# A change to a kernel

A Trainium2 kernel in raw Bass. Each change is traced through the code before it is run; then its result is given, and at the end why.

## The inputs

From the reference program:

~~~python
D_MODEL = 1024
BATCH = 1
SEQ = 512
DEPTH = 1
CHUNK = 64
Q_BLOCK = 128
EPS = 1e-6
GLA_HEADS = 4
GLA_DK = D_MODEL // 2 // GLA_HEADS
GLA_DV = D_MODEL // GLA_HEADS
GLA_GATE_RANK = 16
GLA_GATE_TEMP = 16.0
DSA_HEADS = 8
DSA_HEAD_DIM = 128
IDX_HEADS = 8
IDX_DIM = 64
TOPK_MAX = 256
N_GROUPS = 4
EXPERTS_PER_GROUP = 8
N_EXPERTS = N_GROUPS * EXPERTS_PER_GROUP
TOP_K_EXPERTS = 2
EXPERT_HIDDEN = D_MODEL // 2
GLA_QK_W = GLA_HEADS * GLA_DK
GLA_V_W = GLA_HEADS * GLA_DV
DSA_W = DSA_HEADS * DSA_HEAD_DIM
IN_SPLITS = (GLA_QK_W, GLA_QK_W, GLA_V_W, GLA_GATE_RANK, GLA_V_W,
             DSA_W, DSA_W, DSA_W, IDX_HEADS * IDX_DIM, IDX_DIM, IDX_HEADS,
             D_MODEL, D_MODEL)
IN_WIDTH = sum(IN_SPLITS)
kernel_name = "hybrid_gla_dsa_hiermoe_block"
_drawn_inputs = setup_inputs
def setup_inputs(seed: int = 0) -> dict:
    key = jax.random.key(seed)
    ks = jax.random.split(key, 24)
    f32 = jnp.float32
    L, D, F = DEPTH, D_MODEL, EXPERT_HIDDEN
    def nrm(k, shape, scale):
        return jax.random.normal(k, shape, f32) * scale
    return {
        "x": nrm(ks[0], (BATCH, SEQ, D), 1.0),
        "norm1_g": 1.0 + nrm(ks[1], (L, D), 0.05),
        "w_in": nrm(ks[2], (L, D, IN_WIDTH), D ** -0.5),
        "gla_w_a2": nrm(ks[3], (L, GLA_GATE_RANK, GLA_QK_W), GLA_GATE_RANK ** -0.5),
        "gla_b_a": nrm(ks[4], (L, GLA_QK_W), 0.02),
        "gla_norm_g": 1.0 + nrm(ks[5], (L, GLA_DV), 0.05),
        "dsa_q_norm_g": 1.0 + nrm(ks[6], (L, DSA_HEAD_DIM), 0.05),
        "dsa_k_norm_g": 1.0 + nrm(ks[7], (L, DSA_HEAD_DIM), 0.05),
        "idx_k_ln_g": 1.0 + nrm(ks[8], (L, IDX_DIM), 0.05),
        "idx_k_ln_b": nrm(ks[9], (L, IDX_DIM), 0.02),
        "w_branch_gla": nrm(ks[10], (L, GLA_V_W, D), GLA_V_W ** -0.5),
        "w_branch_dsa": nrm(ks[11], (L, DSA_W, D), DSA_W ** -0.5),
        "w_out": nrm(ks[12], (L, D, D), D ** -0.5),
        "norm2_g": 1.0 + nrm(ks[13], (L, D), 0.05),
        "w_router_group": nrm(ks[14], (L, D, N_GROUPS), D ** -0.5),
        "b_router_group": nrm(ks[15], (L, N_GROUPS), 0.01),
        "w_router_expert": nrm(ks[16], (L, D, N_EXPERTS), D ** -0.5),
        "b_router_expert": nrm(ks[17], (L, N_EXPERTS), 0.01),
        "w_exp_gate": nrm(ks[18], (L, N_EXPERTS, D, F), D ** -0.5),
        "w_exp_up": nrm(ks[19], (L, N_EXPERTS, D, F), D ** -0.5),
        "w_exp_down": nrm(ks[20], (L, N_EXPERTS, F, D), F ** -0.5),
    }
def setup_inputs(seed=0):
    import zlib
    import numpy as np
    out = dict(_drawn_inputs(seed))
    spreads = {}
    factors = {'gla_b_a': 5.175,
     'dsa_q_norm_g': 3.841,
     'dsa_k_norm_g': 3.947,
     'idx_k_ln_b': 3.817,
     'b_router_group': 31.508,
     'b_router_expert': 5.509}
    for name, (base, spread) in spreads.items():
        noise = np.random.default_rng([zlib.crc32(name.encode()), seed]).standard_normal(out[name].shape)
        drawn = base * np.exp(spread * noise) if base else spread * noise
        out[name] = __import__('jax').numpy.asarray(drawn.astype(out[name].dtype))
    for name, factor in factors.items():
        out[name] = (out[name] * factor).astype(out[name].dtype)
    return out
~~~

## The kernel

This version passes the check below. Parts that the changes do not touch are left out, as marked.

~~~python
from contextlib import ExitStack
import numpy as np
import concourse.bass as bass
from concourse import mybir
ALU = mybir.AluOpType
ACT = mybir.ActivationFunctionType
F32 = mybir.dt.float32
F32R = mybir.dt.float32r
BF16 = mybir.dt.bfloat16
I32 = mybir.dt.int32
U32 = mybir.dt.uint32
AX = mybir.AxisListType.X
P = 128
# ... lines 14 to 32 left out
def encoder_block(nc, x, norm1_g, w_in, gla_w_a2, gla_b_a, gla_norm_g, dsa_q_norm_g, dsa_k_norm_g,
# ... lines 34 to 36 left out
    _, S, D = x.shape
# ... lines 38 to 50 left out
    T = S // P
    K = D // P
# ... lines 53 to 77 left out
    with ExitStack() as ctx:
# ... lines 79 to 100 left out
        bank = [ctx.enter_context(nc.psum_tensor(f"bank{i}", [P, 512], F32)) for i in range(8)]
# ... lines 102 to 126 left out
        xn = piece(10).rearrange("p (t d) -> p t d", t=T)
# ... lines 128 to 131 left out
        SMALL = ID + 32 + IH
        wsm = m2(0, K * SMALL).rearrange("p (k n) -> p k n", k=K)
        wsm_lo = piece_r(11, K * SMALL).rearrange("p (k n) -> p k n", k=K)
        wsm_hi = piece_r(11, K * SMALL, K * SMALL).rearrange("p (k n) -> p k n", k=K)
# ... lines 136 to 188 left out
        ident = sb("ident", [P, P])
        before = sb("before", [P, P], BF16)
# ... lines 191 to 250 left out
        names = """setup_done g1_loaded wsm_loaded small_loaded ms_ready xn_ready xT_ready hT_hi_ready hT_lo_ready
            wsm_hi_ready wsm_lo_ready whi_ready wlo_ready AT_hi_ready AT_lo_ready BT_hi_ready BT_lo_ready
# ... lines 253 to 289 left out
            i, off = at // 2, at % 2 * PAIR
            return (piece(i, words=PAIR, off=off) if kind == w_raw else piece_r(i, PAIR, off)).rearrange(
                "p (k n) -> p k n", k=K)[:, :, q % 2 * P:(q % 2 + 1) * P]
        def four_quarters(kind, b):
            return piece_r(pair_places(2 * b)[kind == w_hi] // 2).rearrange("p (q k n) -> p q k n", q=2, k=K)
        def freed_by(q):
            return q // 4 * 4 + 4 if q // 4 in TOKEN_BLOCKS else q + 1
        def loaded_at(q):
            if q < Q_P:
                return q % 8, q // 8 + 1
            return 4 + q % 4, Q_P // 8 + (q - Q_P) // 4 + 1
        loads_behind, user = [], {}
        for q in range(Q_END):
            place = (pair_places(q // 2)[0], q % 2)
            loads_behind.append(freed_by(user[place]) if place in user else 0)
            user[place] = q
        split_behind = list(loads_behind)
        split_behind[N_DV:N_DV + 4] = [N_DV - 2, N_DV - 2, N_DV - 1, N_DV - 1]
        split_behind[N_SA:N_SA + 2] = [N_DV + 4, N_DV + 4]
        LATER = tuple(range(1, T))
        ADMITTED = slice(P, S)
        def split_through(n):
            upto = n
            while upto < min(n + 4, Q_END - 1) and split_behind[upto + 1] <= n:
                upto += 1
            return upto
        SETUP_EPS, SETUP_WSM, SETUP_IDENT, SETUP_ALL, SETUP_TOKENS = 1, 2, 3, 4, 5
        KI_MEAN, KI_CEN, KI_SQ, KI_VAR = 1, 2, 3, 4
        TILES = 2 * T
        COMB_BANKS = (2, 3, 6)
        COPIED = {3: 0, TILES - 1: 4}
        ADDED = [j for j in range(TILES) if j not in COPIED]
        def last_added(j):
            return TILES * (PAIRS_E - 1) + ADDED.index(j) + 1
        LOTS = {R: 4, R + 1: 4, R + 2: 2, R + 3: 2, 2 * NE - 4: 2, 2 * NE - 3: 2, 2 * NE - 2: 2, 2 * NE - 1: 2}
        def wgu_loads(u):
            return 16 * sum(LOTS.get(v, 1) for v in range(u % R, u + 1, R))
        def wdn_loads(e):
            return 16 * (e // 3 + 3)
        def combined_in(e):
            p, q = divmod(e, 2)
            if p == 0:
                return [], [], []
            tiles = list(range(TILES * (p - 1), TILES * p))
            if p == PAIRS_E - 1:
                return ([], tiles[6:], []) if q else (tiles[:3], tiles[3:4], tiles[4:6])
            tiles = tiles[T * q:T * q + T]
            first = 2 if q else 0
            return tiles[:first], tiles[first:first + 1], tiles[first + 1:]
        assert NE % 3 == 2 and NE % 2 == 0
        UNITS = H * T
        SMALL_DMAS = 9
        def first_rows_T(k):
            return bank[2 + k % 6][:, k // 6 * P:(k // 6 + 1) * P]
        def index_units(n):
            u = 4 * (n - N_GQ - 1)
            return range(max(u, 0), min(max(u + 4, 0), (T - 1) * IH))
        GATE_PASSES = 3 * 2 * K
        early = [2] + [1] * UNITS + [0]
        late = [1] + [1 if u % 5 in (1, 3) else 0 for u in range(1, UNITS + 2)]
        first_pass = [0]
        for u in range(UNITS + 2):
            first_pass.append(min(first_pass[-1] + early[u] + late[u], GATE_PASSES))
        assert first_pass[-1] == GATE_PASSES
        def gate_tiles(u):
            return [p // 3 for p in range(first_pass[u], first_pass[u + 1]) if p % 3 == 2]
        block = ctx.enter_context(nc.Block())
        @block.sync
        def _(sp):
            def load_quarter(q, src):
                sp.dma_start(quarter(w_raw, q), src).then_inc(w_loaded[loaded_at(q)[0]], 16)
            for t in LATER:
                sp.dma_start(x_sb[:, t, :], xd[:, t, :]).then_inc(x_loaded[t], 16)
            sp.dma_start(x_sb[:, 0, :], xd[:, 0, :]).then_inc(x_loaded[0], 16)
            load_quarter(0, wind[:, :, O_IQ:O_IQ + P])
            with nc.allow_non_contiguous_dma(reason="a few narrow columns, once"):
                sp.dma_start(g1c[:, :], norm1_g[0].rearrange("(k p) -> p k", p=P)).then_inc(s["g1_loaded"], 16)
            load_quarter(1, wind[:, :, O_IQ + P:O_IQ + 2 * P])
            sp.wait_ge(s["setup_done"], SETUP_WSM)
            with nc.allow_non_contiguous_dma(reason="a few narrow columns, once"):
                sp.dma_start(wsm[:, :, 0:ID], wind[:, :, O_IK:O_IK + ID]).then_inc(s["wsm_loaded"], 16)
                sp.dma_start(wsm[:, :, ID:ID + RANK], wind[:, :, O_GA:O_GA + RANK]).then_inc(s["wsm_loaded"], 16)
                sp.dma_start(wsm[:, :, ID + 32:ID + 32 + IH], wind[:, :, O_IW:O_IW + IH]).then_inc(s["wsm_loaded"], 16)
            for q in range(2, 4):
                load_quarter(q, wind[:, :, O_IQ + q * P:O_IQ + (q + 1) * P])
            small = s["small_loaded"]
            with nc.allow_non_contiguous_dma(reason="a few narrow columns, once"):
                sp.dma_start(gqk[:, 0:1], dsa_q_norm_g.rearrange("a p -> p a")).then_inc(small, 16)
                sp.dma_start(gqk[:, 1:2], dsa_k_norm_g.rearrange("a p -> p a")).then_inc(small, 16)
                sp.dma_start(lngb[:, 0:1], idx_k_ln_g.rearrange("a p -> p a")).then_inc(small, 16)
                sp.dma_start(lngb[:, 1:2], idx_k_ln_b.rearrange("a p -> p a")).then_inc(small, 16)
                sp.dma_start(router_b[:, 0:G], b_router_group[0].partition_broadcast(P)).then_inc(small, 16)
                sp.dma_start(router_b[:, G:G + NE], b_router_expert[0].partition_broadcast(P)).then_inc(small, 16)
                sp.dma_start(g2c[:, :], norm2_g[0].rearrange("(k p) -> p k", p=P)).then_inc(small, 16)
                sp.dma_start(g2w[:, :], norm2_g[0].rearrange("(p k) -> p k", k=K)).then_inc(small, 16)
                sp.dma_start(wr[:, :, 0:G], w_router_group[0].rearrange("(k p) n -> p k n", p=P)).then_inc(small, 16)
            block_at = (O_IQ, O_GQ, O_GK, O_GV, O_GV + BLK, O_GR, O_GR + BLK, O_DQ, O_DQ + BLK, O_DK, O_DK + BLK,
                        O_DV, O_DV + BLK, O_SA, O_SA + BLK, O_SB, O_SB + BLK)
            def load_next(q):
                if loads_behind[q]:
                    sp.wait_ge(s["acc_ready"], loads_behind[q])
                if q in (N_DV + 2, N_DV + 3):
                    sp.wait_ge(s["o_ready"], T)
                if q in (N_SA, N_SA + 1):
# ... lines 394 to 428 left out
            def load(u, ks=CHUNKS[0]):
# ... lines 430 to 433 left out
                sp.dma_start(w_place[u % R][:, ks, :], src[u // 2][:, ks, :]).then_inc(wgu_loaded[u % R], 16)
            def load_both(e, ks, u):
                sp.dma_start(w_place[2 * e % R][:, ks, :], wgd[e][:, ks, :]).then_inc(wgu_loaded[u % R], 16)
                sp.dma_start(w_place[(2 * e + 1) % R][:, ks, :], wud[e][:, ks, :]).then_inc(wgu_loaded[u % R], 16)
# ... lines 438 to 508 left out
                        .then_inc(s["m_w"], 16)
            for j in ADDED:
                hf, t = divmod(j, T)
                sp.wait_ge(s["x_added"], last_added(j))
                sp.dma_start(outd[:, t, hf * BLK:(hf + 1) * BLK], x2[:, t, hf * BLK:(hf + 1) * BLK])\
                    .then_inc(s["out_stored"], 16)
            sp.wait_ge(s["out_stored"], 16 * TILES)
        @block.tensor
        def _(pe):
            mm, tr = nc.tensor.matmul, nc.tensor.transpose
            def begin(n):
                if n >= 2:
                    pe.wait_ge(acc_free[n % 2], n // 2)
            def feature_pass(n, i):
                if i == 0:
                    begin(n)
                    pe.wait_ge(s["whi_ready"], n + 1)
                if i == 2:
                    pe.wait_ge(s["wlo_ready"], n + 1)
                w, h = quarter(w_lo if i == 2 else w_hi, n), hT_lo if i == 1 else hT_hi
                cols = ADMITTED if n < N_GQ else slice(0, S)
                for k in range(K):
                    last = mm(bank[n % 2][:, cols], w[:, k, :], h[:, k, cols],
                              start=(i == 0 and k == 0), stop=(i == 2 and k == K - 1))
                if i == 2:
                    last.then_inc(s["acc_ready"], 1)
            def feature_tile(n):
                for i in range(3):
                    feature_pass(n, i)
            def token_tile(n):
                begin(n)
                b, t = divmod(n, 4)
                pe.wait_ge(s["whi_ready"], 4 * b + 4)
                hi, lo = four_quarters(w_hi, b), four_quarters(w_lo, b)
                for h, w in ((hT_hi, hi), (hT_lo, hi), (hT_hi, lo)):
                    if w is lo:
                        pe.wait_ge(s["wlo_ready"], 4 * b + 4)
                    for k in range(K):
                        last = mm(bank[n % 2][:, :], h[:, k, t * P:(t + 1) * P], w[:, :, k, :],
                                  start=(w is hi and h is hT_hi and k == 0), stop=(w is lo and k == K - 1))
                last.then_inc(s["acc_ready"], 1)
            pe.wait_ge(s["setup_done"], SETUP_IDENT)
            for i, t in enumerate(LATER):
                pe.wait_ge(s["xn_ready"], i + 1)
                for k in range(K):
                    last = tr(bank[k][:, t * P:(t + 1) * P], xn[:, t, k * P:(k + 1) * P], ident[:, :])
                    if t == T - 1:
                        last.then_inc(s["xT_ready"], 1)
            pe.wait_ge(s["whi_ready"], 1)
# ... lines 558 to 563 stand in the diff
                    pe.wait_ge(s["hT_lo_ready"], 1)
                first_tile(w_hi, hT_hi, k)
                if k == K - 2:
                    pe.wait_ge(s["wlo_ready"], 1)
                    for j in range(K - 2):
# ... lines 569 to 581 stand in the diff
            pe.wait_ge(s["hT_lo_ready"], 2 * K)
            for w, h in ((wsm_hi, hT_hi), (wsm_lo, hT_hi), (wsm_hi, hT_lo)):
                for k in range(K):
                    last = mm(bank[6][0:SMALL, :], w[:, k, :], h[:, k, :],
                              start=(w is wsm_hi and h is hT_hi and k == 0), stop=(h is hT_lo and k == K - 1))
            last.then_inc(s["small_ready"], 1)
            for c in range(2, 4):
                feature_tile(N_IQ + c)
                if c == 2:
                    pe.wait_ge(s["ki_evicted"], 1)
                    mm(bank[7][0:ID, :], mean_i[:, :], ki_raw[0:ID, :], start=True, stop=True)\
                        .then_inc(s["ki_norm_step"], 1)
                if c == 3:
                    pe.wait_ge(s["small_evicted"], 1)
                    pe.wait_ge(s["ki_norm_step"], KI_SQ)
                    mm(bank[6][0:ID, :], mean_i[:, :], ki_sq[0:ID, :], start=True, stop=True)\
                        .then_inc(s["ki_norm_step"], 1)
                    pe.wait_ge(s["ki_norm_step"], KI_CEN)
                    for t in range(T):
                        last = tr(bank[7][:, t * IH:(t + 1) * IH], wiT[0:IH, t * P:(t + 1) * P], ident[0:IH, 0:IH])
                    last.then_inc(s["wi_ps"], 1)
            def index_logits(u):
                i, h = u // IH + 1, u % IH
                n, half = (i + 1) * P, slice(h % 2 * ID, h % 2 * ID + ID)
                if u >= 4:
                    pe.wait_ge(s["relu_ready"], u - 3)
                mm(bank[2 + u % 4][:, 0:n], qiT[half, h // 2, i * P:(i + 1) * P], kiT[half, 0:n],
                   start=True, stop=True).then_inc(s["idx_logit_ready"], 1)
            for n in range(N_GQ, N_GV):
                (feature_tile if n < N_GK else token_tile)(n)
                if n == N_GQ + 1:
                    for i in range(2):
                        pe.wait_ge(acc_free[i], (N_IQ + 4) // 2)
                    pe.wait_ge(s["kiT_ready"], 1)
                for u in index_units(n):
                    index_logits(u)
            def gate_product(t):
                mm(bank[2][:, :], gate_in[0:GATE_ROWS, t * P:(t + 1) * P], gate_w[0:GATE_ROWS, :],
                   start=True, stop=True).then_inc(s["a_ready"], 1)
            for n in range(N_GV, N_GR):
                token_tile(n)
                t = n - N_GV - 1
                if t == -1:
                    pe.wait_ge(s["relu_ready"], (T - 1) * IH)
                    pe.wait_ge(s["small_w_ready"], 2)
                    pe.wait_ge(s["small_evicted"], 1)
                    gate_product(0)
                elif t < T:
                    if t + 1 < T:
# ... lines 631 to 676 left out
            def out_transposes(t, hf):
# ... lines 678 to 680 left out
                for k in range(4):
                    last = tr(bank[7][:, k * P:(k + 1) * P], gr[:, t, (4 * hf + k) * P:(4 * hf + k + 1) * P],
                              ident[:, :])
# ... lines 684 to 708 left out
            def prob_transposes(u):
# ... lines 710 to 712 left out
                for j in range(u % T + 1):
                    last = tr(bank[4 + u % 2][:, j * P:(j + 1) * P], prob[u % 3][:, j * P:(j + 1) * P], ident[:, :])
# ... lines 715 to 778 left out
            def x2_transposes(t, hf):
# ... lines 780 to 782 left out
                for k in range(4):
                    last = tr(bank[hf][:, k * P:(k + 1) * P], x2[:, t, (4 * hf + k) * P:(4 * hf + k + 1) * P],
                              ident[:, :])
# ... lines 786 to 814 left out
            def out_pass(n, i, ks):
# ... lines 816 to 822 left out
                for k in ks:
# ... lines 824 to 856 left out
            def first_rows(t, ks=range(K)):
# ... lines 858 to 861 left out
                if t == 0:
                    pe.wait_ge(s["x2_ready"], 2 * T if K - 1 in ks else T + 1)
                for k in ks:
# ... lines 865 to 896 left out
            def gather_transposes(b, done, ks=range(K)):
                for k in ks:
                    last = tr(bank[4 + k // 4 * 3][:, k % 4 * P:(k % 4 + 1) * P],
                              xg[b].rearrange("p (q k) -> p k q", k=K)[:, k, :], ident[:, :])
                if K - 1 in ks:
# ... lines 902 to 912 left out
            def hidden_transposes(done):
                for c in range(2):
                    last = tr(bank[5][:, c * P:(c + 1) * P], hid.rearrange("p (q c) -> p c q", c=2)[:, c, :], ident[:, :])
# ... lines 916 to 936 left out
            def combine_last():
                p = PAIRS_E - 1
                pe.wait_ge(s["x_added"], TILES * p)
                for j, b in COPIED.items():
                    hf, t = divmod(j, T)
                    mm(bank[b][:, :], ident[:, :], x2[:, t, hf * BLK:(hf + 1) * BLK], start=True, stop=False)
# ... lines 943 to 963 left out
            def next_rows(p, ks=range(K)):
                pe.wait_ge(s["he_ready"], 2 * p)
                pe.wait_ge(xg_loaded[p % 2], 16 * ((p + 1) // 2))
                gather_transposes(p % 2, s["xg_T"], ks)
# ... lines 968 to 1000 left out
                with pe.Fori(0, n_more) as t:
                    pe.wait_ge(s["m_xg"], t * 16 + 16)
                    gather_transposes(0, s["xg_T"])
                    pe.wait_ge(s["m_w"], t * 48 + 48)
                    pe.wait_ge(s["he_ready"], t + (NE + 1))
                    gate_up(bank[0], both_of(0)[0], 0, s["gu_ready"])
                    pe.wait_ge(s["hid_ready"], t + (NE + 1))
                    hidden_transposes(s["hidT_ps"])
                    pe.wait_ge(s["hidT_ready"], t + (NE + 1))
                    down(bank[1], [wdn[0][:, h] for h in range(2)], 0, s["y_ready"])
                    pe.wait_ge(s["y_lo_ready"], t * 2 + (2 * NE + 2))
                    pe.wait_ge(s["m_pick"], t * 2 + 2)
                    for j in range(TILES):
                        hf, i = divmod(j, T)
                        if j >= 3:
                            pe.wait_ge(s["m_added"], t * TILES + (j - 2))
                        combine_tile(bank[COMB_BANKS[j % 3]][:, :], m_pick[hf], y_hi[0][hf], y_lo[0][hf], i, s["m_comb"])
                    pe.wait_ge(s["m_added"], t * TILES + TILES)
            combine_last()
        @block.scalar
        def _(act):
            A = nc.scalar.activation
            act.wait_ge(s["setup_done"], SETUP_EPS)
            A(orr[:, 0:1], eps[:, 0:1], ACT.Sqrt)
            def square_rows(i, t):
                act.wait_ge(x_loaded[t], 16)
                A(xn[:, t, :], x_sb[:, t, :], ACT.Square, scale=float(D) ** -0.5,
                  accum_out=ms[:, t:t + 1]).then_inc(s["ms_ready"], 1)
            def root_rows(i, t):
                act.wait_ge(s["ms_ready"], i + 1)
                A(ms[:, t:t + 1], ms[:, t:t + 1], ACT.Sqrt, bias=eps[:, 0:1]).then_inc(s["rs_ready"], 1)
            for i, t in enumerate((*LATER, 0)):
                square_rows(i, t)
                root_rows(i, t)
            done = [1]
            def split_hi(upto):
                while done[0] <= min(upto, Q_END - 1):
                    q = done[0]
                    act.wait_ge(w_loaded[loaded_at(q)[0]], 16 * loaded_at(q)[1])
                    if q == N_DV:
                        act.wait_ge(s["kv_ready"], 2 * T)
                    A(quarter(w_hi, q), quarter(w_raw, q), ACT.Copy).then_inc(s["whi_ready"], 1)
                    done[0] += 1
            def before_tile(n):
                split_hi(split_through(n))
            act.wait_ge(s["g1_loaded"], 16)
            for k in range(K):
                act.wait_ge(s["xT_ready"], k + 1)
                A(hT_hi[:, k, ADMITTED], bank[k][:, ADMITTED], ACT.Copy, scale=g1c[:, k:k + 1])\
# ... lines 1050 to 1063 stand in the diff
                n = N_IQ + c
                before_tile(n)
                act.wait_ge(s["acc_ready"], n + 1)
                A(qiT[:, c, ADMITTED], bank[n % 2][:, ADMITTED], ACT.Copy).then_inc(acc_free[n % 2], 1)
                if c == 2:
                    act.wait_ge(s["ki_norm_step"], KI_CEN)
                    A(ki_sq[0:ID, :], ki_cen[0:ID, :], ACT.Square).then_inc(s["ki_norm_step"], 1)
                if c == 3:
                    act.wait_ge(s["ki_norm_step"], KI_VAR)
                    A(ki_raw[0:ID, :], bank[6][0:ID, :], ACT.Sqrt, bias=eps[0:ID, 0:1]).then_inc(s["ki_std_ready"], 1)
            def evict_tokens(n, first, dst, func=ACT.Copy):
                half, t = divmod(n - first, T)
                act.wait_ge(s["acc_ready"], n + 1)
                A(dst[:, t, half * BLK:(half + 1) * BLK], bank[n % 2][:, :], func).then_inc(acc_free[n % 2], 1)
            for n in range(N_GQ, N_GV):
                before_tile(n)
                if n < N_GK:
                    act.wait_ge(s["acc_ready"], n + 1)
                    A(gqT[:, n - N_GQ, :], bank[n % 2][:, :], ACT.Copy, scale=float(DK) ** -0.5)\
                        .then_inc(acc_free[n % 2], 1)
                else:
                    evict_tokens(n, N_GK, gk)
                for u in index_units(n):
                    w = (u // IH + 2) * P
                    act.wait_ge(s["idx_logit_ready"], u + 1)
                    if u >= 2:
                        act.wait_ge(s["relu_used"], u - 1)
                    A(relu[u % 2][:, 0:w], bank[2 + u % 4][:, 0:w], ACT.Relu).then_inc(s["relu_ready"], 1)
            def gate_log(t):
                act.wait_ge(s["a_abs"], t + 1)
                A(g_log, g_abs, ACT.Exp).then_inc(s["act_s"], 1)
                act.wait_ge(s["act_s"], t + 1)
                A(g_abs, g_log, ACT.Ln, bias=one[:, 0:1]).then_inc(s["a_exp"], 1)
            for n in range(N_GV, N_GR):
                before_tile(n)
                evict_tokens(n, N_GV, gv)
                t = n - N_GV - 1
                if t == -1:
                    gate_log(0)
                elif t < T:
                    act.wait_ge(s["suf_ready"], t + 1)
                    A(g_kd, bank[3][:, :], ACT.Exp).then_inc(s["kd_ready"], 1)
                    act.wait_ge(s["ind_ready"], t + 1)
                    A(decay[:, :, 2 * t:2 * t + 2], bank[4][:, 0:2 * GH].rearrange("p (h c) -> p h c", h=GH),
                      ACT.Exp).then_inc(s["decay_ready"], 1)
                    if t + 1 < T:
                        gate_log(t + 1)
            for n in range(N_GR, N_Q):
                before_tile(n)
# ... lines 1113 to 1118 left out
            def evict_out(t, hf):
                act.wait_ge(s["oT_ready"], 2 * t + hf + 1)
                A(AT[:, 4 * hf:4 * hf + 4, t * P:(t + 1) * P],
                  bank[7][:, :].rearrange("p (k t) -> p k t", k=4), ACT.Copy).then_inc(s["AT_ready"], 1)
            for j in range(2 * H):
# ... lines 1124 to 1130 left out
                A(sq_hi[j % 2], sq[j % 2], ACT.Copy).then_inc(s["qk_sq_ready"], 1)
# ... lines 1132 to 1158 left out
            def hi_of(dst, src, k, done_):
                A(dst[:, k], src[:, k], ACT.Copy).then_inc(s[done_], 1)
            act.wait_ge(s["AT_ready"], 2 * T)
            for u in range(UNITS + 2):
# ... lines 1163 to 1167 left out
                if u >= 2:
# ... lines 1169 to 1173 left out
                    A(probT[v % 3][:, 0:n], bank[4 + v % 2][:, 0:n], ACT.Copy).then_inc(s["pT_evicted"], 1)
                    if v % T == 0 and v >= T:
                        act.wait_ge(s["av_done"], v)
                        h = v // T - 1
                        A(BT[:, h, :], bank[6 + h % 2][:, :], ACT.Copy).then_inc(s["BT_ready"], 1)
# ... lines 1179 to 1186 left out
            A(BT[:, H - 1, :], bank[6 + (H - 1) % 2][:, :], ACT.Copy).then_inc(s["BT_ready"], 1)
# ... lines 1188 to 1214 left out
            def evict_x2T(t, hf):
                act.wait_ge(s["x2T_ps"], T * hf + t + 1)
                A(x2T[:, 4 * hf:4 * hf + 4, t * P:(t + 1) * P],
                  bank[hf][:, :].rearrange("p (k t) -> p k t", k=4), ACT.Copy).then_inc(s["x2T_ready"], 1)
# ... lines 1219 to 1234 left out
            def high_parts(onto, b, q, done):
                for hf in range(2):
                    half = (hf + q) % 2
                    rows = slice(half * WIDE, (half + 1) * WIDE)
                    A(y_hi[b][hf][rows, :], onto[rows, :], ACT.Copy).then_inc(done, 1)
# ... lines 1240 to 1243 left out
            for e in range(NE):
# ... lines 1245 to 1248 left out
                A(hidT, bank[5][:, 0:HALF].rearrange("p (c h s) -> p c h s", c=2, h=2), ACT.Copy)\
                    .then_inc(s["hidT_ready"], 1)
                if e in (0, NE - 2):
                    silu(e + 1)
                act.wait_ge(s["y_ready"], e + 1)
                if p >= 2:
                    act.wait_ge(s["comb_ps"], TILES * (p - 1))
                high_parts(y_bank(e), p % 2, q, s["y_hi_ready"])
            n_more = act.value_load(own_i[0:1, MORE:MORE + 1], min_val=0, max_val=MORE)
            with act.If(n_more > 0):
                act.wait_ge(s["comb_ps"], TILES * (PAIRS_E - 1))
                with act.Fori(0, n_more) as t:
                    act.wait_ge(s["m_xg"], t * 16 + 16)
                    A(m_scratch[0:WIDE, :], xg[0][0:WIDE, :], ACT.Square, scale=float(D) ** -0.5,
                      accum_out=m_ms[0:WIDE, :]).then_inc(s["m_sq"], 1)
                    act.wait_ge(s["m_sq"], t + 1)
                    A(m_ms[0:WIDE, :], m_ms[0:WIDE, :], ACT.Sqrt, bias=eps[0:WIDE, 0:1]).then_inc(s["m_root"], 1)
                    act.wait_ge(s["gu_ready"], t + (NE + 1))
                    act.wait_ge(s["m_rs"], t * 3 + 3)
                    A(silu_g, gate_half(0), ACT.Silu, scale=m_sc[:, 0:1]).then_inc(s["silu_ready"], 1)
                    act.wait_ge(s["hidT_ps"], t + (NE + 1))
                    A(hidT, bank[5][:, 0:HALF].rearrange("p (c h s) -> p c h s", c=2, h=2), ACT.Copy)\
                        .then_inc(s["hidT_ready"], 1)
                    act.wait_ge(s["y_ready"], t + (NE + 1))
                    high_parts(bank[1], 0, 0, s["y_hi_ready"])
            for i, (j, b) in enumerate(COPIED.items()):
                hf, t = divmod(j, T)
                act.wait_ge(s["comb_ps"], TILES * (PAIRS_E - 1) + j + 1)
                A(x2[:, t, hf * BLK:(hf + 1) * BLK], bank[b][:, :], ACT.Copy).then_inc(s["act_s"], 1)
                act.wait_ge(s["act_s"], 2 * T + i + 1)
                act.dma_start(outd[:, t, hf * BLK:(hf + 1) * BLK], x2[:, t, hf * BLK:(hf + 1) * BLK])\
                    .then_inc(s["out_stored"], 16)
            act.wait_ge(s["out_stored"], 16 * TILES)
        @block.vector
        def _(dve):
            V = nc.vector
            st = Steps(dve, s["dve_s"])
            st.did(V.memset(gate_in[0:GATE_LO, :].bitcast(F32), 1.0))
            st.did(V.memset(gate_in[GATE_LO:GATE_HI_AGAIN, :].bitcast(F32), 0.0))
            st.did(V.memset(gate_in[GATE_HI_AGAIN:GATE_ROWS, :].bitcast(F32), 1.0))
            def norm_rows(i, t):
                dve.wait_ge(s["rs_ready"], i + 1)
                st.did(V.reciprocal(rs[:, t:t + 1], ms[:, t:t + 1]))
                st.settle()
                V.tensor_scalar(xn[:, t, :], x_sb[:, t, :], rs[:, t:t + 1], None, ALU.mult).then_inc(s["xn_ready"], 1)
            def lo_of_rows(n, k, cols, picture):
                dve.wait_ge(s["hT_hi_ready"], n + k + 1)
                V.scalar_tensor_tensor(hT_lo[:, k, cols], picture, g1c[:, k:k + 1],
                                       hT_hi[:, k, cols].bitcast(F32), ALU.mult, ALU.subtract)\
# ... lines 1298 to 1307 stand in the diff
            V.tensor_tensor(wsm_lo, wsm, wsm_hi.bitcast(F32), ALU.subtract).then_inc(s["wsm_lo_ready"], 1)
            dve.wait_ge(s["small_ready"], 1)
            V.tensor_copy(ki_raw[0:ID, :], bank[6][0:ID, :]).then_inc(s["ki_evicted"], 1)
            V.tensor_copy(gate_in[GATE_HI:GATE_HI + RANK, :], bank[6][ID:ID + RANK, :])
            st.did(V.tensor_copy(gate_in[GATE_HI_AGAIN:GATE_HI_AGAIN + RANK, :], bank[6][ID:ID + RANK, :]))
            st.settle()
            V.tensor_tensor(gate_in[GATE_LO:GATE_LO + RANK, :], bank[6][ID:ID + RANK, :],
                            gate_in[GATE_HI_AGAIN:GATE_HI_AGAIN + RANK, :].bitcast(F32), ALU.subtract)
            V.tensor_scalar(wiT[0:IH, :], bank[6][ID + 32:ID + 32 + IH, :], float(ID) ** -0.5 * float(IH) ** -0.5,
                            None, ALU.mult).then_inc(s["small_evicted"], 1)
            dve.wait_ge(s["ki_evicted"], 1)
            dve.wait_ge(s["ki_norm_step"], KI_MEAN)
            V.tensor_tensor(ki_cen[0:ID, :], ki_raw[0:ID, :], bank[7][0:ID, :], ALU.subtract)\
                .then_inc(s["ki_norm_step"], 1)
            dve.wait_ge(s["ki_std_ready"], 1)
            st.did(V.reciprocal(ki_raw[0:ID, :], ki_raw[0:ID, :]))
            st.settle()
            dve.wait_ge(s["ki_norm_step"], KI_CEN)
            st.did(V.scalar_tensor_tensor(kiT[0:ID, :], ki_cen[0:ID, :], lngb[:, 0:1], ki_raw[0:ID, :],
                                          ALU.mult, ALU.mult))
            st.settle()
            st.did(V.tensor_scalar(kiT[0:ID, :], kiT[0:ID, :], lngb[:, 1:2], None, ALU.add))
            st.settle()
            V.tensor_copy(kiT[ID:2 * ID, :], kiT[0:ID, :]).then_inc(s["kiT_ready"], 1)
            dve.wait_ge(s["wi_ps"], 1)
            V.tensor_copy(wi[:, :, :], bank[7][:, 0:T * IH].rearrange("p (t h) -> p t h", t=T))\
                .then_inc(s["wi_ready"], 1)
            dve.wait_ge(s["wi_ready"], 1)
            u = 0
            for i in range(1, T):
                n = (i + 1) * P
                for h in range(IH):
                    dve.wait_ge(s["relu_ready"], u + 1)
                    if h == 0:
                        V.tensor_scalar(bias[i][:, :], relu[u % 2][:, 0:n], wi[:, i, 0:1], None, ALU.mult)\
                            .then_inc(s["relu_used"], 1)
                    else:
                        dve.wait_ge(s["relu_used"], u)
                        V.scalar_tensor_tensor(bias[i][:, :], relu[u % 2][:, 0:n], wi[:, i, h:h + 1],
                                               bias[i][:, :], ALU.mult, ALU.add).then_inc(s["relu_used"], 1)
                    u += 1
                dve.wait_ge(s["relu_used"], u)
                st.did(V.memset(bias[i][0:CHUNK, n - CHUNK:n], NEG))
            st.settle()
            ROUNDS = TOPK // 8
            rounds = [0]
            def topk_round():
                if rounds[0] < ROUNDS:
                    rounds[0] += 1
# ... lines 1357 to 1731 left out
                    V.scalar_tensor_tensor(hid, up_half(0), m_sc[:, 1:2], silu_g,
                                           ALU.mult, ALU.mult).then_inc(s["hid_ready"], 1)
                    for hf in range(2):
                        dve.wait_ge(s["y_hi_ready"], t * 2 + (2 * NE + hf + 1))
                        low_part(bank[1], 0, 0, hf, s["y_lo_ready"])
                    for j in range(TILES):
                        dve.wait_ge(s["m_comb"], t * TILES + (j + 1))
                        add_tile(j, bank[COMB_BANKS[j % 3]][:, :]).then_inc(s["m_added"], 1)
                    dve.wait_ge(s["m_added"], t * TILES + TILES)
            for j in ADDED:
                dve.wait_ge(s["comb_ps"], TILES * (PAIRS_E - 1) + j + 1)
                dve.wait_ge(s["x_added"], TILES * (PAIRS_E - 1))
                add_tile(j, bank[COMB_BANKS[ADDED.index(j) % 3]][:, :]).then_inc(s["x_added"], 1)
        @block.gpsimd
        def _(pool):
            Q = nc.gpsimd
            st = Steps(pool, s["pool_s"])
            def step(instruction):
                st.did(instruction)
                st.settle()
            Q.memset(eps[:, :], EPS).then_inc(s["setup_done"], 1)
            Q.memset(wsm[:, :, :], 0.0).then_inc(s["setup_done"], 1)
            pool.wait_ge(s["setup_done"], SETUP_WSM)
            def ones_where(tile, value, *selects):
                step(Q.memset(tile, value))
                for base, cm, pattern in selects:
                    step(Q.affine_select(out=tile, in_=tile, compare_op=ALU.is_ge, fill=0.0, base=base,
                                           pattern=pattern, channel_multiplier=cm))
            ones_where(ident[:, :], 1.0, (0, 1, [[-1, P]]), (0, -1, [[1, P]]))
            pool.engine_nop().then_inc(s["setup_done"], 1)
            ones_where(mean_m[:, :].bitcast(F32), 1.0 / HD)
            ones_where(mean_i[:, :], 1.0 / ID)
            ones_where(one[:, :], 1.0)
            ones_where(ones_b[:, :], 1.0)
            ones_where(before[:, :], 1.0, (-1, -1, [[1, P]]))
            inv = 1.0 / GATE_TEMP
            ones_where(suffix[:, :], inv, (-1, 1, [[-1, P]]))
            step(Q.memset(suffix[CHUNK:P, 0:CHUNK], 0.0))
            ones_where(chunk_of[:, 0:1], inv, (CHUNK - 1, -1, [[0, 1]]))
            ones_where(chunk_of[:, 1:2], inv, (-CHUNK, 1, [[0, 1]]))
            step(Q.memset(no_token[:, :, 0], S))
            step(Q.memset(no_token[:, :, 1], 0))
            step(Q.memset(row_more[:, 0:1], S))
            step(Q.memset(row_more[:, 1:2], 0))
            step(Q.memset(bias0[:, :], 0.0))
            Q.memset(bias0[0:CHUNK, CHUNK:P], NEG).then_inc(s["bias_ready"], 1)
            def split_lo(first, end):
                for q in range(first, end):
                    pool.wait_ge(s["whi_ready"], q + 1)
# ... lines 1781 to 1786 stand in the diff
                step(Q.iota(entry[:, k, :, 0], pattern=[[P, T]], base=0, channel_multiplier=1))
            step(Q.iota(tok_less[:, :], pattern=[[P, T]], base=-S, channel_multiplier=1,
                          allow_small_or_imprecise_dtypes=True))
            step(Q.memset(slot_no[:, SLOTS:WIDE], -1.0))
            step(Q.iota(slot_no[:, 0:SLOTS], pattern=[[1, SLOTS]], base=0, channel_multiplier=0,
                          allow_small_or_imprecise_dtypes=True))
            step(Q.iota(eio[:, :], pattern=[[1, NE]], base=0, channel_multiplier=0,
                          allow_small_or_imprecise_dtypes=True))
            step(Q.iota(gio[:, :].rearrange("p (g e) -> p g e", g=G), pattern=[[1, G], [0, EPG]], base=0,
                          channel_multiplier=0, allow_small_or_imprecise_dtypes=True))
# ... lines 1797 to 1808 stand in the diff
                .then_inc(s["small_w_ready"], 1)
            pool.wait_ge(s["xn_ready"], T)
            pool.dma_start(wa2[0:RANK, :], gla_w_a2[0]).then_inc(s["gla_loaded"], 16)
            pool.dma_start(wa2[RANK:RANK + 1, :], gla_b_a).then_inc(s["gla_loaded"], 16)
            pool.dma_start(gnorm[:, :], gla_norm_g[0].partition_broadcast(P)).then_inc(s["gla_loaded"], 16)
            lo_end = split_through(N_Q - 1) + 1
            split_lo(3, N_GK)
            step(Q.memset(gate_w[0:GATE_ROWS, :].bitcast(F32), 0.0))
            pool.wait_ge(s["gla_loaded"], 48)
            st.did(Q.tensor_copy(gate_w[GATE_HI:GATE_HI + RANK + 1, :], wa2[0:RANK + 1, :]))
            st.settle()
            st.did(Q.tensor_copy(gate_w[GATE_LO:GATE_LO + RANK + 1, :], wa2[0:RANK + 1, :]))
            st.settle()
            Q.tensor_tensor(gate_w[GATE_HI_AGAIN:GATE_HI_AGAIN + RANK + 1, :], wa2[0:RANK + 1, :],
                            gate_w[GATE_HI:GATE_HI + RANK + 1, :].bitcast(F32), ALU.subtract)\
                .then_inc(s["small_w_ready"], 1)
            pool.wait_ge(s["small_w_ready"], 2)
            split_lo(N_GK, lo_end)
            for j in range(2 * H):
                split_lo(lo_end, split_through(N_Q + j) + 1)
                lo_end = split_through(N_Q + j) + 1
                pool.wait_ge(s["qk_sq_ready"], 2 * j + 2)
                Q.tensor_tensor(sq_lo[j % 2], sq[j % 2], sq_hi[j % 2].bitcast(F32), ALU.subtract)\
                    .then_inc(s["qk_sq_lo_ready"], 1)
            split_lo(lo_end, N_SA + 2)
            pool.wait_ge(s["o_normed"], T)
            Q.iota(tok_iota, pattern=[[1, S]], base=0, channel_multiplier=0,
                   allow_small_or_imprecise_dtypes=True).then_inc(s["setup_done"], 1)
            def head_lo(which, k):
                src, lo, hi = (AT, AT_lo, AT_hi) if which == "AT" else (BT, BT_lo, BT_hi)
                pool.wait_ge(s[which + "_hi_ready"], k + 1)
                Q.tensor_tensor(lo[:, k, :], src[:, k, :], hi[:, k, :].bitcast(F32), ALU.subtract)\
                    .then_inc(s[which + "_lo_ready"], 1)
            split = N_SA + 2
            for u in range(UNITS + 2):
                for n in gate_tiles(u):
                    split_lo(split, N_SA + n + 4)
                    split = N_SA + n + 4
                if u >= T and u % T == 0:
                    head_lo("AT", u // T - 1)
                if u > T and u % T == 2 and u // T - 1 < H - 1:
                    head_lo("BT", u // T - 1)
            head_lo("BT", H - 1)
            split_lo(split, Q_P + 4)
            split_lo(Q_P + 4, Q_END)
            pool.wait_ge(wout_lo_ready[0], K)
            for k in range(K):
                pool.wait_ge(s["wout_hi_ready"], K + k + 1)
                Q.tensor_tensor(wout_lo[1][:, k, :], wout_sb[1][:, k, :], wout_hi[1][:, k, :].bitcast(F32),
# ... lines 1858 to 1926 left out
~~~

## The check

Each version is built for the chip and then run in the instruction-level simulator with its race detector on. The run must end, and the outputs must be finite and agree with the reference within bounds. A version can fail by a data race, a semaphore race, a deadlock, NaN or inf, wrong values, a read of memory that it has not written, or a refusal by the build. The simulator fills memory that was never written with NaN and refuses most reads of bytes that still belong to an earlier tile.

## Change 1, to the kernel above

~~~diff
--- before.py
+++ after.py
@@ -558,6 +558,10 @@
             def first_tile(w, h, k):
                 return mm(bank[0][:, ADMITTED], quarter(w, 0)[:, k, :], h[:, k, ADMITTED],
                           start=(w is w_hi and h is hT_hi and k == 0), stop=(w is w_lo and k == K - 1))
+            def first_rows_up(ks):
+                for k in ks:
+                    last = tr(first_rows_T(k), xn[:, 0, k * P:(k + 1) * P], ident[:, :])
+                return last
             for k in range(K):
                 pe.wait_ge(s["hT_hi_ready"], k + 1)
                 if k == 0:
@@ -569,13 +573,14 @@
                         first_tile(w_lo, hT_hi, j)
                 pe.wait_ge(s["hT_lo_ready"], k + 1)
                 first_tile(w_hi, hT_lo, k)
+                if k == 5:
+                    pe.wait_ge(s["xn_ready"], T)
+                    first_rows_up(range(4))
+            last = first_rows_up(range(4, K))
+            last.then_inc(s["xT_ready"], 1)
             for k in range(K - 2, K):
                 last = first_tile(w_lo, hT_hi, k)
             last.then_inc(s["acc_ready"], 1)
-            pe.wait_ge(s["xn_ready"], T)
-            for k in range(K):
-                last = tr(first_rows_T(k), xn[:, 0, k * P:(k + 1) * P], ident[:, :])
-            last.then_inc(s["xT_ready"], 1)
             feature_tile(N_IQ + 1)
             pe.wait_ge(s["setup_done"], SETUP_ALL)
             pe.wait_ge(s["wsm_lo_ready"], 1)
@@ -1050,14 +1055,14 @@
                     .then_inc(s["hT_hi_ready"], 1)
             act.wait_ge(s["whi_ready"], 1)
             split_hi(1)
-            act.wait_ge(s["wsm_loaded"], 48)
-            A(wsm_hi, wsm, ACT.Copy).then_inc(s["wsm_hi_ready"], 1)
             act.wait_ge(s["xT_ready"], K + 1)
             for k in range(K):
                 if k >= 6:
                     act.wait_ge(s["hT_lo_ready"], K + k - 5)
                 A(hT_hi[:, k, 0:P], first_rows_T(k), ACT.Copy, scale=g1c[:, k:k + 1])\
                     .then_inc(s["hT_hi_ready"], 1)
+            act.wait_ge(s["wsm_loaded"], 48)
+            A(wsm_hi, wsm, ACT.Copy).then_inc(s["wsm_hi_ready"], 1)
             act.wait_ge(s["setup_done"], SETUP_ALL)
             split_hi(2)
             for c in range(4):
@@ -1298,10 +1303,10 @@
                     .then_inc(s["hT_lo_ready"], 1)
             for i, t in enumerate(LATER):
                 norm_rows(i, t)
+            norm_rows(T - 1, 0)
             dve.wait_ge(s["g1_loaded"], 16)
             for k in range(K):
                 lo_of_rows(0, k, ADMITTED, bank[k][:, ADMITTED])
-            norm_rows(T - 1, 0)
             for k in range(K):
                 lo_of_rows(K, k, slice(0, P), first_rows_T(k))
             dve.wait_ge(s["wsm_hi_ready"], 1)
@@ -1781,6 +1786,7 @@
                     Q.tensor_tensor(quarter(w_lo, q), quarter(w_raw, q), quarter(w_hi, q).bitcast(F32),
                                     ALU.subtract).then_inc(s["wlo_ready"], 1)
             pool.wait_ge(w_loaded[0], 16)
+            pool.wait_ge(s["xn_ready"], T)
             Q.tensor_copy(quarter(w_hi, 0), quarter(w_raw, 0)).then_inc(s["whi_ready"], 1)
             split_lo(0, 1)
             for k in range(TOP_E):
@@ -1797,12 +1803,13 @@
             step(Q.iota(tio[:, :], pattern=[[1, MORE]], base=0, channel_multiplier=0,
                           allow_small_or_imprecise_dtypes=True))
             pool.engine_nop().then_inc(s["setup_done"], 1)
+            split_lo(1, 2)
             tab = row_token.rearrange("(p n) a -> p (n a)", p=SLOTS)
             pool.dma_start(tab, no_token[0:SLOTS].rearrange("p n a -> p (n a)")).then_inc(s["table_zero"], 16)
             with nc.allow_non_contiguous_dma(reason="the routers' columns"):
                 pool.dma_start(wr[:, :, G:G + NE], w_router_expert[0].rearrange("(k p) n -> p k n", p=P))\
                     .then_inc(s["wr_loaded"], 16)
-            split_lo(1, 3)
+            split_lo(2, 3)
             pool.wait_ge(s["wr_loaded"], 16)
             pool.wait_ge(s["small_loaded"], 16 * SMALL_DMAS)
             Q.tensor_tensor(wr[:, :, :], wr[:, :, :], g2c[:, :].unsqueeze(2).to_broadcast([P, K, G + NE]), ALU.mult)\
~~~

### Trace

1. The hunks in order.
 - PE: adds `first_rows_up(ks)`, transposing `xn[:, 0, ...]` into `first_rows_T(k)`, which is `bank[2 + k % 6]`.
 - PE: four transposes move inside the first-tile loop at k = 5, behind `xn_ready >= T`. The other four follow the loop and carry the ninth `xT_ready` increment. The old block after `acc_ready` goes.
 - ACT: the `wsm_loaded` wait and the `wsm_hi` copy move behind the loop over the first 128 token rows.
 - DVE: `norm_rows(T - 1, 0)` moves ahead of the `lo_of_rows(0, ...)` loop.
 - Pool: an `xn_ready >= T` wait is put before the copy of quarter 0 into `w_hi`.
 - Pool: `split_lo(1, 3)` becomes `split_lo(1, 2)` after the `setup_done` nop, and `split_lo(2, 3)` at the old place.

2. Sizes: S = 512 and D = 1024, so T = 4, K = 8, LATER = (1, 2, 3), ADMITTED = 128:512. `first_rows_T`: k = 0..5 gives banks 2..7, columns 0:128; k = 6 and 7 give banks 2 and 3, columns 128:256. The LATER transposes filled columns 128:512 of banks 0..7.

3. Do the four early transposes overwrite rows still to be read, or meet a reader in a bank? They write banks 2, 3, 4, 5. Ahead of them in trip k = 5 stands `pe.wait_ge(s["hT_lo_ready"], k + 1)`, that is 6. DVE increments that semaphore once per `lo_of_rows(0, k, ...)`, in order, so DVE has finished banks 0..5. Each of those waited `hT_hi_ready` at k + 1, so ACT has finished reading banks 0..5 too. ACT and DVE can now touch only banks 6 and 7 in this phase. The Trainium skill's PSUM page makes two engines in one bank and quadrant a collision; here the banks are disjoint.

4. Do the last four meet a reader? They go to banks 6, 7, 2, 3. Trip k = 7 waits `hT_lo_ready` at 8, so all eight LATER pictures have been consumed by both engines. The k = 6 transpose covers bank 2, columns 128:256, whose old contents were read by step 3. It leaves columns 0:128, written at k = 0, alone: a transpose clears bits, not data, outside its output. ACT starts on the first rows only at `act.wait_ge(s["xT_ready"], K + 1)`, 9, which no earlier increment can meet: the LATER loop gives exactly 8. The ninth sits on the last transpose, and PE matmul-type instructions complete in program order.

5. Does the interleaving harm the open accumulation in bank 0? The group starts with `first_tile(w_hi, hT_hi, 0)`, `start` true. Trips 0..7 add, trip 6 adds the `w_lo` terms j = 0..5, and k = 6, 7 add after the loop with `stop` at 7. The transposes touch banks 2..7 only, so no `first_mm`-style clear reaches bank 0. All 24 products are still issued once.

6. Is `xn[:, 0, :]` complete when PE reads it? Its writers are the ACT Square, used as scratch output, and DVE's `tensor_scalar`. ACT goes Square, `ms_ready`, Sqrt, `rs_ready`; DVE's `norm_rows(3, 0)` waits `rs_ready` 4, settles the reciprocal, then increments `xn_ready` to 4. PE waits `xn_ready` at T = 4 before `first_rows_up(range(4))`, and the later four follow in order. LATER still takes counts 1..3, since `norm_rows` runs for i = 0, 1, 2 first.

7. Does the DVE move make a cycle? `norm_rows(3, 0)` needs `rs_ready` 4, which ACT issues before `act.wait_ge(s["g1_loaded"], 16)`. ACT needs only `x_loaded[t]`, `ms_ready` and `setup_done` 1 for that. SP issues the `x_sb` loads unconditionally. No PE or Pool work lies on that path beyond the first memset, so DVE cannot stall there for ever.

8. Does the Pool wait make one? `whi_ready` 1 now needs `xn_ready` 4, which step 7 shows independent of quarter 0. PE waits `whi_ready` 1 only after the LATER transposes, and ACT only after its eight `hT_hi` evictions; those need `xT_ready` 1..8 from PE, issued before PE's wait. `wlo_ready` 1, needed by PE at k = 6, follows in `split_lo(0, 1)`.

9. Pool `split_lo(1, 2)` waits `whi_ready` 2, which is ACT's `split_hi(1)`. ACT reaches it after `whi_ready` 1, and it needs the load of quarter 1, which SP issues before its only wait so far. The nop for `setup_done` 4 still comes before this new stall, so ACT's and PE's SETUP_ALL waits do not lie behind it. `whi_ready` has two incrementers, but ACT waits for 1 before its own, so no threshold is met by the wrong one.

10. The delayed DMAs of `tab` and the router columns keep their order and semaphores. The router product still waits `wr_loaded` 16. The consumer of `table_zero` is in the left-out lines, but the DMA still increments the same semaphore by the same amount.

11. Does the moved `wsm_hi` copy deadlock? ACT trips k = 6, 7 wait `hT_lo_ready` at 9 and 10, given by DVE's `lo_of_rows(K, 0)` and `(K, 1)`, which need `hT_hi_ready` 9 and 10 from ACT trips 0 and 1. DVE waits `wsm_hi_ready` only after all eight, and these need only ACT trips up to 7. The chain goes forward: ACT rows, DVE rows, `wsm_hi`, `wsm_lo`, then PE's small product. SP's three narrow loads do not depend on it.

12. Bank sharing in that phase: ACT k = 6 reads bank 2 after DVE finished k = 0 there; k = 7 reads bank 3 after DVE k = 1. DVE k = 6 waits `hT_hi_ready` 15, when ACT is on bank 3 or done. PE meanwhile works in bank 0, then bank 1 for `feature_tile(N_IQ + 1)`; neither holds first rows. PE's write to bank 6 waits `hT_lo_ready` 2K = 16, and by then ACT has also left it.

13. Does that feature tile read unfinished data? n = 1 is below N_GQ, so it reads only `h[:, k, cols]` with ADMITTED columns, all written by `hT_hi_ready` 8 and `hT_lo_ready` 8. Its weights wait `whi_ready` 2 and `wlo_ready` 2.

14. Could a later tenant of `xn`'s or `wsm`'s place now come too soon? The reads of `xn[:, 0]` moved before the first `acc_ready`, so anything gated by `acc_ready` is safer. `wsm_hi` stays between `split_hi(1)` and `split_hi(2)`, and PE still waits `wsm_lo_ready`. The `wsm` place's later users stand partly in omitted lines; the chain to `small_ready` is unchanged.

15. Legality: the new calls are the old transposes, fp32 from SBUF into fp32 PSUM with the same `ident`, which the `SETUP_IDENT` wait covers. No new shape or buffer arises.

16. No fault was found. The riskiest new access is the early write of banks 2..5 while ACT and DVE evict others; `pe.wait_ge(s["hT_lo_ready"], k + 1)` at k = 5 closes it, and the same wait at k = 7 closes the rest. The forecast is a pass, with small doubt for omitted lines.

Verdict before the run: it passes the check (chance of passing: 93 in 100).

### Result

The version passed the check.

## Why change 1 passed

A near version failed with a data race:

~~~text
PsumBankConflict: PSUM bank conflict (core 0): PE WRITE(bank4) and the earlier Activation READ(bank4) both use PSUM bank 4, partitions 0-31, and nothing orders them: the earlier instruction is Activation instruction #14 and engine PE is only synchronized with Activation instructions through #13.
Prior Instruction I-5711 : ACT Activation wait:S[xT_ready]>=5 out=[dt.float32r@piece0_r_53_set+2176:[[4096, 128], [1, 384]]] in=[dt.float32@bank4_set+128:[[512, 128], [1, 384]], 0, dt.float32@g1c_set+4:[[8, 128], [1, 1]], 0] func=ActivationFunctionType.Copy  update:S[hT_hi_ready]++1
[cut]
~~~

From that version to this one:

~~~diff
--- before.py
+++ after.py
@@ -340,5 +340,4 @@
         UNITS = H * T
         SMALL_DMAS = 9
-        FIRST_ROWS_AT = 3
         def first_rows_T(k):
             return bank[2 + k % 6][:, k // 6 * P:(k // 6 + 1) * P]
@@ -560,4 +559,8 @@
                 return mm(bank[0][:, ADMITTED], quarter(w, 0)[:, k, :], h[:, k, ADMITTED],
                           start=(w is w_hi and h is hT_hi and k == 0), stop=(w is w_lo and k == K - 1))
+            def first_rows_up(ks):
+                for k in ks:
+                    last = tr(first_rows_T(k), xn[:, 0, k * P:(k + 1) * P], ident[:, :])
+                return last
             for k in range(K):
                 pe.wait_ge(s["hT_hi_ready"], k + 1)
@@ -571,9 +574,9 @@
                 pe.wait_ge(s["hT_lo_ready"], k + 1)
                 first_tile(w_hi, hT_lo, k)
-                if k == FIRST_ROWS_AT:
+                if k == 5:
                     pe.wait_ge(s["xn_ready"], T)
-                    for j in range(K):
-                        last = tr(first_rows_T(j), xn[:, 0, j * P:(j + 1) * P], ident[:, :])
-                    last.then_inc(s["xT_ready"], 1)
+                    first_rows_up(range(4))
+            last = first_rows_up(range(4, K))
+            last.then_inc(s["xT_ready"], 1)
             for k in range(K - 2, K):
                 last = first_tile(w_lo, hT_hi, k)
~~~

The weak place is a first-row transpose landing in a bank whose rows 128:512 ACT or DVE still reads. `first_rows_T` maps k to `bank[2 + k % 6]`.

The near version issued all eight transposes at k = 3 (`FIRST_ROWS_AT = 3`). PE had then waited `hT_hi_ready` and `hT_lo_ready` only to 4, which covers banks 0..3, but the third transpose, j = 2, writes bank 4. The message names that pair: PE WRITE(bank4) against the ACT read waiting `xT_ready` 5. Its output offset 2176 = 4·512 + 128 is the k = 4 eviction. ACT's earlier work is one warm-up Sqrt and eight norm instructions, so k = 4 is #14 and k = 3 is #13, as the message says.

Here the first four transposes wait at k = 5 behind `pe.wait_ge(s["hT_lo_ready"], k + 1)`, value 6. DVE raises that count only after its own `hT_hi_ready` wait, so ACT and DVE have both finished banks 0..5, and the writes go to 2..5. Banks 6, 7, 2 and 3 follow after trip 7 has waited for 8.

The rule against unordered sharing of a bank is in the message and on the Trainium skill's PSUM page, which counts it per bank and quadrant. Columns 0:128 being disjoint from 128:512 does not help.

The trace in hindsight. The forecast was right. Step 3 decided it: the wait for 6 covers banks 2..5; step 4 covers banks 6, 7, 2 and 3 through the wait for 8. The recounts hold: 24 products, `xT_ready` 8 then 9, `hT_lo_ready` 9 and 10 for ACT's trips 6 and 7, `hT_hi_ready` 15 for DVE's k = 6. Step 14 (later users of `wsm`) and step 10 (`table_zero`'s consumer) rested partly on left-out lines, as did the fp32 type of `xn` in step 15, since `piece` is not printed. The pass settles those doubts for the simulator; a run on the chip is not run.

To carry over. When transposes into PSUM are moved up among evictions, list the bank of each one and check that the semaphore count already waited on covers every engine still reading that bank, even at other columns.
